# A change to a kernel

A Trainium2 kernel in Tile. Each change is traced through the code before it is run; then its result is given, and at the end why.

## The inputs

From the reference program:

~~~python
D_MODEL = 1024
BATCH = 1
SEQ = 2048
DEPTH = 2
MEM_LEN = 256
MIX_W = D_MODEL
GROUP_W = MIX_W // 4
N_FOX_HEADS = 4
N_SB_HEADS = 4
N_MLA_HEADS = 4
N_MEM_HEADS = 4
HEAD_DIM = GROUP_W // 4
MLA_Q_RANK = 256
MLA_KV_RANK = 128
MLA_NOPE = HEAD_DIM
MLA_ROPE = 32
MLA_V = GROUP_W // N_MLA_HEADS
ROPE_THETA = 10000.0
BLOCK_Q = 128
LN_EPS = 1e-5
RMS_EPS = 1e-6
FOX_FORGET_BIAS_INIT = 3.0
DEEPNORM_ALPHA = (2 * DEPTH) ** 0.25
DEEPNORM_BETA = (8 * DEPTH) ** -0.25
SPLIT_SIZES = (GROUP_W, GROUP_W, GROUP_W, N_FOX_HEADS,
               GROUP_W, GROUP_W, GROUP_W,
               MLA_Q_RANK, MLA_KV_RANK, MLA_ROPE,
               GROUP_W,
               MIX_W)
IN_COLS = sum(SPLIT_SIZES)
kernel_name = 'hybrid_fox_stickbreak_mla_memory_deepnorm'
_drawn_inputs = setup_inputs
def setup_inputs(seed: int = 0) -> dict:
    key = jax.random.key(seed)
    ks = jax.random.split(key, 18)
    f32 = jnp.float32
    nrm = lambda k, shape: jax.random.normal(k, shape, f32)
    return {
        'x': nrm(ks[0], (BATCH, SEQ, D_MODEL)),
        'mem': nrm(ks[1], (BATCH, MEM_LEN, D_MODEL)),
        'ln_in_g': 1.0 + 0.02 * nrm(ks[2], (D_MODEL,)),
        'ln_in_b': 0.02 * nrm(ks[3], (D_MODEL,)),
        'mem_ln_g': 1.0 + 0.02 * nrm(ks[4], (D_MODEL,)),
        'mem_ln_b': 0.02 * nrm(ks[5], (D_MODEL,)),
        'w_in': nrm(ks[6], (DEPTH, D_MODEL, IN_COLS)) * D_MODEL ** -0.5,
        'b_forget': FOX_FORGET_BIAS_INIT + 0.1 * nrm(ks[7], (DEPTH, N_FOX_HEADS)),
        'mla_q_norm_g': 1.0 + 0.02 * nrm(ks[8], (DEPTH, MLA_Q_RANK)),
        'w_mla_q_up': nrm(ks[9], (DEPTH, MLA_Q_RANK, N_MLA_HEADS * (MLA_NOPE + MLA_ROPE))) * MLA_Q_RANK ** -0.5,
        'mla_kv_norm_g': 1.0 + 0.02 * nrm(ks[10], (DEPTH, MLA_KV_RANK)),
        'w_mla_kv_up': nrm(ks[11], (DEPTH, MLA_KV_RANK, N_MLA_HEADS * (MLA_NOPE + MLA_V))) * MLA_KV_RANK ** -0.5,
        'w_mem_kv': nrm(ks[12], (DEPTH, D_MODEL, 2 * GROUP_W)) * D_MODEL ** -0.5,
        'w_out': nrm(ks[13], (DEPTH, MIX_W, D_MODEL)) * (MIX_W ** -0.5 * DEEPNORM_BETA),
        'ln_g': 1.0 + 0.02 * nrm(ks[14], (DEPTH, D_MODEL)),
        'ln_b': 0.02 * nrm(ks[15], (DEPTH, D_MODEL)),
    }
def setup_inputs(seed=0):
    import zlib
    import numpy as np
    out = dict(_drawn_inputs(seed))
    spreads = {}
    factors = {'mem': 3.798,
     'ln_in_g': 2.77,
     'ln_in_b': 2.906,
     'mem_ln_g': 8.0,
     'mem_ln_b': 8.0,
     'b_forget': 64.0,
     'mla_q_norm_g': 8.0,
     'w_mla_q_up': 3.846,
     'mla_kv_norm_g': 8.0,
     'w_mla_kv_up': 3.198,
     'w_mem_kv': 3.494}
    for name, (base, spread) in spreads.items():
        noise = np.random.default_rng([zlib.crc32(name.encode()), seed]).standard_normal(out[name].shape)
        drawn = base * np.exp(spread * noise) if base else spread * noise
        out[name] = __import__('jax').numpy.asarray(drawn.astype(out[name].dtype))
    for name, factor in factors.items():
        out[name] = (out[name] * factor).astype(out[name].dtype)
    return out
~~~

## The kernel

This version passes the check below. Parts that the changes do not touch are left out, as marked.

~~~python
import math
from contextlib import ExitStack
import concourse.bass as bass
import concourse.tile as tile
from concourse import bass_isa, mybir
from concourse.masks import make_identity
from concourse._compat import with_exitstack
F16 = mybir.dt.float16
BF16 = mybir.dt.bfloat16
F32 = mybir.dt.float32
I32 = mybir.dt.int32
AF = mybir.ActivationFunctionType
ALU = mybir.AluOpType
AX = mybir.AxisListType
D = 1024
S = 2048
DEPTH = 2
MEM = 256
P = 128
KC = D // P
NT = S // P
NCH = S // 512
LN_EPS = 1e-5
RMS_EPS = 1e-6
ALPHA = (2 * DEPTH) ** 0.25
HEAD_SCALE = 0.125
MLA_SCALE = 96.0 ** -0.5
EXPM = 0x7F800000
NEG = -1.0e38
C_Q = {"fox": 0, "sb": 772, "mem": 1956}
C_K = {"fox": 256, "sb": 1028}
C_V = {"fox": 512, "sb": 1284}
C_F, C_CQ, C_KR, C_G = 768, 1540, 1924, 2212
E20 = 2.0 ** -20
PAIRS = [("sb", 0), ("sb", 1), ("fox", 0), ("fox", 1), ("mla", 0), ("mla", 1), ("mem", 0), ("mem", 1)]
KCOF = {"fox": 0, "sb": 2, "mla": 4, "mem": 6}
@with_exitstack
def hybrid_kernel(ctx: ExitStack, tc: tile.TileContext, x, mem, ln_in_g, ln_in_b, mem_ln_g, mem_ln_b,
# ... lines 39 to 44 left out
    def pool(name, bufs, space=None):
        if space is None:
            return ctx.enter_context(tc.tile_pool(name=name, bufs=bufs))
        return ctx.enter_context(tc.tile_pool(name=name, bufs=bufs, space=space))
    cp = pool("cp", 1)
    hp = pool("hp", NCH)
    kp = pool("kp", 5)
    vp = pool("vp", 5)
    qp = pool("qp", 2)
    qrp = pool("qrp", 1)
    stp = pool("stp", 2)
    rawp = pool("rawp", 2)
    wp = pool("wp", 4)
    ptp = pool("ptp", 8)
    sbp = pool("sbp", 2)
    phl = pool("phl", 2)
    gp = pool("gp", 1)
    op = pool("op", 1)
    bigp = pool("bigp", 2)
    smp = pool("smp", 6)
    scp = pool("scp", 1)
    ps_s = pool("ps_s", 2, bass.MemoryType.PSUM)
    ps_o = pool("ps_o", 2, bass.MemoryType.PSUM)
    ps_p = pool("ps_p", 2, bass.MemoryType.PSUM)
    dr = pool("dr", 1, bass.MemoryType.DRAM)
    V, A, G, T = nc.vector, nc.scalar, nc.gpsimd, nc.tensor
    dma = nc.sync.dma_start
    dmaT = nc.sync.dma_start_transpose
    uid = [0]
    def nm(s):
        uid[0] += 1
        return f"{s}_{uid[0]}"
    id_bf = cp.tile([P, P], BF16, name="id_bf")
    make_identity(nc, id_bf)
    id_f = cp.tile([P, P], F32, name="id_f")
    make_identity(nc, id_f)
    masks = {}
    for kind, base in (("c", 0), ("s", -1)):
        m = cp.tile([P, P], BF16, name="mask_" + kind)
        G.memset(m, 0.0)
        G.affine_select(m, m, pattern=[[-1, P]], compare_op=ALU.is_ge, fill=NEG, base=base, channel_multiplier=1)
        masks[kind] = m
    one = cp.tile([P, 1], F32, name="one")
    V.memset(one, 1.0)
    sc_all = scp.tile([P, 400], F32, name="sc_all")
    sc_at = [0]
    def sc_tile(n=1):
        sc_at[0] += n
        assert sc_at[0] <= 400
        return sc_all[:, sc_at[0] - n:sc_at[0]]
    def pow2(bound, n=1):
        s, u = sc_tile(n), sc_tile(n)
        V.tensor_scalar(bound, bound, 2.0 ** -90, None, op0=ALU.max)
        V.tensor_scalar(s.bitcast(I32), bound.bitcast(I32), EXPM, EXPM, op0=ALU.bitwise_and, op1=ALU.bitwise_xor)
        V.tensor_scalar(u.bitcast(I32), bound.bitcast(I32), EXPM, None, op0=ALU.bitwise_and)
        V.tensor_scalar(s, s, 2.0 ** 13, None, op0=ALU.mult)
        V.tensor_scalar(u, u, 2.0 ** -14, None, op0=ALU.mult)
        return s, u
    def absmax(dst, src):
        V.tensor_reduce(dst, src, axis=AX.X, op=ALU.max, apply_absolute_value=True)
    def allmax(m, n):
        r = smp.tile([P, 8], F32, name=nm("am"), tag="sm")
        G.partition_all_reduce(r[:, :n], m[:, :n], P, bass_isa.ReduceOp.max)
        return r
    def split(hi, lo, src, s, eng=0):
        A.activation(hi, src, AF.Copy, scale=s)
        V.scalar_tensor_tensor(lo, src, s, hi, op0=ALU.mult, op1=ALU.subtract)
    def wprep(srcs, n=P):
        raws, res = [], []
        m = smp.tile([P, 8], F32, name=nm("wm"), tag="sm")
        for j, src in enumerate(srcs):
            r = rawp.tile([P, KC, n], F32, name=nm("raw"), tag="raw")
            dma(r, src.rearrange("(k p) n -> p k n", p=P))
            absmax(m[:, j:j + 1], r.rearrange("p k n -> p (k n)"))
            raws.append(r)
        if len(srcs) > 1:
            V.tensor_reduce(m[:, 7:8], m[:, :len(srcs)], axis=AX.X, op=ALU.max)
            b = allmax(m[:, 7:8], 1)
        else:
            b = allmax(m, 1)
        s, u = pow2(b[:, 0:1])
        for r in raws:
            w = wp.tile([P, 2, KC, n], F16, name=nm("w"), tag="w")
            split(w[:, 0], w[:, 1], r, s)
            res.append(w)
        return res, s, u
    def bound_gb(g, b, f):
        m = smp.tile([P, 8], F32, name=nm("gb"), tag="sm")
        absmax(m[:, 0:1], g)
        if b is None:
            V.tensor_scalar(m[:, 2:3], m[:, 0:1], f, None, op0=ALU.mult)
        else:
            absmax(m[:, 1:2], b)
            V.tensor_scalar(m[:, 2:3], m[:, 0:1], m[:, 1:2], f, op0=ALU.add, op1=ALU.mult)
        return pow2(m[:, 2:3])
    def rsqrt(v, n):
        y = smp.tile([P, 8], F32, name=nm("ry"), tag="sm")[:, :n]
        t = smp.tile([P, 8], F32, name=nm("rt"), tag="sm")[:, :n]
        V.tensor_scalar(y.bitcast(I32), v.bitcast(I32), 1, None, op0=ALU.logical_shift_right)
        V.tensor_scalar(y.bitcast(I32), y.bitcast(I32), -1.0, float(0x5F3759DF), op0=ALU.mult, op1=ALU.add)
        for _ in range(4):
            V.scalar_tensor_tensor(t, y, 0.5, y, op0=ALU.mult, op1=ALU.mult)
            V.tensor_tensor(t, t, v, op=ALU.mult)
            V.scalar_tensor_tensor(y, t, 1.5, y, op0=ALU.subtract, op1=ALU.mult)
        V.tensor_copy(v, y)
    def load_gb(g, b):
        t = bigp.tile([P, 2, D], F32, name=nm("gb"), tag="big")
        dma(t[:, 0], g.partition_broadcast(P))
        dma(t[:, 1], b.partition_broadcast(P))
        return t
    def layer_norm(xt, gb):
        st = smp.tile([P, 2, 6], F32, name=nm("bst"), tag="bst")
        xv = xt.rearrange("p (a f) -> p a f", a=2)
        for a in range(2):
            V.bn_stats(st[:, a], xv[:, a])
        mv = smp.tile([P, 8], F32, name=nm("mv"), tag="sm")
        V.bn_aggr(mv[:, 0:2], st)
        V.tensor_scalar(mv[:, 2:3], mv[:, 1:2], LN_EPS, None, op0=ALU.add)
        rsqrt(mv[:, 2:3], 1)
        V.tensor_scalar(xt, xt, mv[:, 0:1], mv[:, 2:3], op0=ALU.subtract, op1=ALU.mult)
        G.tensor_tensor(xt, xt, gb[:, 0], op=ALU.mult)
        V.tensor_tensor(xt, xt, gb[:, 1], op=ALU.add)
    def to_T(xt, s, dst_hi, dst_lo):
        h = phl.tile([P, 2, D], F16, name=nm("hl"), tag="phl")
        split(h[:, 0], h[:, 1], xt, s)
        dmaT(dst_hi, h[:, 0])
        dmaT(dst_lo, h[:, 1])
    def mm3(ps, lw, rw, first=True, last=True):
        n = len(lw)
        for k in range(n):
            (lh, ll), (rh, rl) = lw[k], rw[k]
            T.matmul(ps, lh, rh, start=(first and k == 0), stop=False)
            T.matmul(ps, lh, rl, start=False, stop=False)
            T.matmul(ps, ll, rh, start=False, stop=(last and k == n - 1))
    def hilo(ps, s, rows=P, n=512):
        t = stp.tile([P, 2, 512], F16, name=nm("hilo"), tag="hilo")
        A.activation(t[:rows, 0, :n], ps, AF.Copy, scale=s)
        V.scalar_tensor_tensor(t[:rows, 1, :n], ps, s, t[:rows, 0, :n], op0=ALU.mult, op1=ALU.subtract)
        return t
    def k_stack(t, dst, n):
        for h in range(2):
            for a in range(2):
                dma(dst[a * 64:(a + 1) * 64, h, :n], t[h * 64:(h + 1) * 64, a, :n])
    def q_stack(t, dst):
        for h in range(2):
            dma(dst[0:64, h], t[h * 64:(h + 1) * 64])
            dma(dst[64:128, h, 0], t[h * 64:(h + 1) * 64, 1])
            dma(dst[64:128, h, 1], t[h * 64:(h + 1) * 64, 0])
    memTd = dr.tile([P, 2, KC, MEM], F16, name="memTd")
    def mem_prologue():
        gb = load_gb(mem_ln_g, mem_ln_b)
        s, u = bound_gb(gb[:, 0], gb[:, 1], 32.0)
        mt = [ptp.tile([P, KC, MEM], F16, name=nm("memT"), tag="pt") for _ in range(2)]
        for t in range(2):
            xt = rawp.tile([P, D], F32, name=nm("mx"), tag="raw")
            dma(xt, mem[t * P:(t + 1) * P])
            layer_norm(xt, gb)
            to_T(xt, s, mt[0][:, :, t * P:(t + 1) * P], mt[1][:, :, t * P:(t + 1) * P])
        for a in range(2):
            dma(memTd[:, a], mt[a])
        return s, u
    def scores(kind, h, i, b, qs, ks, qr, kr):
        n = min(1024, (i + 1) * P - 1024 * b)
        ps = ps_s.tile([P, 1024], F32, name=nm("s"), tag="s")
# ... lines 209 to 224 left out
        return ps, n
    def emit_T(hl, n, pt, j):
        for a in range(2):
            dmaT(pt[a][:, 0:n // P, j, :], hl[:, a, :n])
    def softmax_tile(kind, h, i, j, qs, ks, qr, kr, fb, sc, nsc, pts):
        sm = smp.tile([P, 8], F32, name=nm("sm"), tag="sm")
        sbt = sbp.tile([P, S], F32, name=nm("sb"), tag="sb")
# ... lines 232 to 248 left out
        for b in range(nb):
            n = min(1024, n_all - 1024 * b)
            src = sbt[:, b * 1024:b * 1024 + n]
            hl = phl.tile([P, 2, 1024], F16, name=nm("hl"), tag="phl")
# ... lines 253 to 255 left out
    def stick_tile(h, i, j, qs, ks, sc, nsc, pts):
        nb = i // 8 + 1
        carry = None
        for b in range(nb - 1, -1, -1):
            ps, n = scores("sb", h, i, b, qs, ks, None, None)
            at = sbp.tile([P, 2, 1024], F32, name=nm("sg"), tag="sb")
            A.activation(at[:, 1, :n], ps[:, :n], AF.Sigmoid, scale=nsc)
            A.activation(at[:, 0, :n], ps[:, :n], AF.Sigmoid, scale=sc)
            keep, w = at[:, 1, :n], at[:, 0, :n]
            V.tensor_tensor_scan(keep[:, ::-1], keep[:, ::-1], keep[:, ::-1],
                                 1.0 if carry is None else carry, op0=ALU.mult, op1=ALU.bypass)
            if carry is None:
                V.tensor_scalar(w[:, n - 1:n], w[:, n - 1:n], 2.0 ** 15, None, op0=ALU.mult)
            else:
                V.tensor_scalar(w[:, n - 1:n], w[:, n - 1:n], carry, 2.0 ** 15, op0=ALU.mult, op1=ALU.mult)
            V.scalar_tensor_tensor(w[:, :n - 1], w[:, :n - 1], 2.0 ** 15, keep[:, 1:n], op0=ALU.mult, op1=ALU.mult)
            if b:
                ct = smp.tile([P, 8], F32, name=nm("cy"), tag="sm")
                V.tensor_copy(ct[:, 0:1], keep[:, 0:1])
                carry = ct[:, 0:1]
            hl = phl.tile([P, 2, 1024], F16, name=nm("hl"), tag="phl")
            G.tensor_scalar(hl[:, 0, :n], w, 1.0, 1.0, op0=ALU.mult, op1=ALU.mult)
            V.tensor_tensor(hl[:, 1, :n], w, hl[:, 0, :n], op=ALU.subtract)
            emit_T(hl, n, pts[b], j)
    def gate_out(o_ps, ncol, og, h):
        tmp = op.tile([64, 512], F32, name=nm("ot"), tag="ot")
        A.copy(tmp[:, :ncol], o_ps[64:128, :ncol])
        V.tensor_tensor(og[h * 64:(h + 1) * 64, :ncol], o_ps[0:64, :ncol], tmp[:, :ncol], op=ALU.add)
    def emit_g(og, sg, ncol, dst):
        V.scalar_tensor_tensor(og[:, :ncol], og[:, :ncol], 2.0 ** -30, sg, op0=ALU.mult, op1=ALU.mult)
        gh = op.tile([P, 2, 512], F16, name=nm("gh"), tag="gh")
        A.copy(gh[:, 0, :ncol], og[:, :ncol])
        V.tensor_tensor(gh[:, 1, :ncol], og[:, :ncol], gh[:, 0, :ncol], op=ALU.subtract)
        dma(dst, gh[:, :, :ncol])
    def layer(l, hT, s_h, u_h, s_m, u_m, ah):
        gd = dr.tile([KC, P, 2, S], F16, name=f"gd{l}")
        qd = dr.tile([2, P, 2, S], F16, name=f"qd{l}")
        kd = dr.tile([2, P, 2, S], F16, name=f"kd{l}")
        rd = dr.tile([2, 64, 2, S], F16, name=f"rd{l}")
        vd = dr.tile([2, NCH, P, 4, 2, P], F16, name=f"vd{l}")
        krd = dr.tile([P, NT, P], F16, name=f"krd{l}")
        fd = dr.tile([4, S], F32, name=f"fd{l}")
        U_G = sc_tile(8)
        W = w_in[l]
        info = {}
        def hops(c, kcs=range(KC)):
            return [(hT[c][:, 0, k, :], hT[c][:, 1, k, :]) for k in kcs]
        def htile(c, t):
            return [(hT[c][:, 0, k, t * P:(t + 1) * P], hT[c][:, 1, k, t * P:(t + 1) * P]) for k in range(KC)]
        def wops(w):
            return [(w[:, 0, k], w[:, 1, k]) for k in range(KC)]
        def S_of(s, u, s_x, u_x):
            S_, U_ = sc_tile(), sc_tile()
            V.tensor_scalar(S_, s, s_x, E20, op0=ALU.mult, op1=ALU.mult)
            V.tensor_scalar(U_, u, u_x, 2.0 ** 20, op0=ALU.mult, op1=ALU.mult)
            return S_, U_
        def latent():
            gqk = bigp.tile([P, 3, P], F32, name=nm("gqk"), tag="big")
            dma(gqk[:, 0:2].rearrange("p a b -> p (a b)"), mla_q_norm_g[l].partition_broadcast(P))
            dma(gqk[:, 2], mla_kv_norm_g[l].partition_broadcast(P))
            s_cq, u_cq = bound_gb(gqk[:, 0:2].rearrange("p a b -> p (a b)"), None, 16.0)
            s_ck, u_ck = bound_gb(gqk[:, 2], None, 16.0)
            V.tensor_scalar(gqk[:, 0:2], gqk[:, 0:2], s_cq, None, op0=ALU.mult)
            V.tensor_scalar(gqk[:, 2], gqk[:, 2], s_ck, None, op0=ALU.mult)
            (w1, w2), s1, u1 = wprep([W[:, C_CQ:C_CQ + P], W[:, C_CQ + P:C_CQ + 2 * P]])
            (w3,), s3, u3 = wprep([W[:, C_CQ + 2 * P:C_CQ + 3 * P]])
            rawt = rawp.tile([P, KC, 36], F32, name=nm("raw"), tag="raw")
            dma(rawt[:, :, 0:32], W[:, C_KR:C_KR + 32].rearrange("(k p) n -> p k n", p=P))
            dma(rawt[:, :, 32:36], W[:, C_F:C_F + 4].rearrange("(k p) n -> p k n", p=P))
            m = smp.tile([P, 8], F32, name=nm("wm"), tag="sm")
# ... lines 326 to 328 left out
            wsm = qrp.tile([P, 2, 800], F16, name=nm("wsm"), tag="qr")
# ... lines 330 to 335 left out
            u_f = sc_tile()
            V.tensor_scalar(u_f, u4, u_h, None, op0=ALU.mult)
            rq = rawp.tile([P, 2, 4, 96], F32, name=nm("raw"), tag="raw")
            dma(rq, w_mla_q_up[l].rearrange("(k p) (h d) -> p k h d", p=P, d=96))
            m = smp.tile([P, 8], F32, name=nm("wm"), tag="sm")
            absmax(m[:, 0:1], rq.rearrange("p k h d -> p (k h d)"))
            b = allmax(m, 1)
            s5, u5 = pow2(b[:, 0:1])
            wq = bigp.tile([P, 2, 2, 2, 256], F16, name=nm("wq"), tag="big")
            for k in range(2):
                for p in range(2):
                    for src, dst in (
                        (rq[:, k, 2 * p:2 * p + 2, 0:64], lambda a: wq[:, a, k, p, 0:128].rearrange("q (h d) -> q h d", h=2)),
                        (rq[:, k, 2 * p:2 * p + 2, 64:96], lambda a: wq[:, a, k, p, 128:192].rearrange("q (h d) -> q h d", h=2)),
                        (rq[:, k, 2 * p:2 * p + 2, 80:96], lambda a: wq[:, a, k, p, 192:256].rearrange("q (h d) -> q h d", h=2)[:, :, 0:16]),
                        (rq[:, k, 2 * p:2 * p + 2, 64:80], lambda a: wq[:, a, k, p, 192:256].rearrange("q (h d) -> q h d", h=2)[:, :, 16:32]),
                    ):
                        split(dst(0), dst(1), src, s5)
            rk = rawp.tile([P, 4, 2, 64], F32, name=nm("raw"), tag="raw")
            dma(rk, w_mla_kv_up[l].rearrange("p (h t d) -> p h t d", h=4, t=2))
            m = smp.tile([P, 8], F32, name=nm("wm"), tag="sm")
# ... lines 357 to 365 left out
            V.tensor_tensor(S_c, S_kn, S_kr, op=ALU.min)
            V.tensor_scalar(a_n, S_c, U_kn, E20, op0=ALU.mult, op1=ALU.mult)
            V.tensor_scalar(a_r, S_c, U_kr, E20, op0=ALU.mult, op1=ALU.mult)
            V.tensor_tensor(sc, U_kn, U_kr, op=ALU.max)
            V.tensor_scalar(sc, sc, U_q, MLA_SCALE, op0=ALU.mult, op1=ALU.mult)
            V.tensor_scalar(nsc, sc, -1.0, None, op0=ALU.mult)
            info["mla"] = (sc, nsc)
            info["mla_v"] = U_kn
            f_all = sbp.tile([4, S], F32, name=nm("fall"), tag="sb")
            for c in range(NCH):
                raw = sbp.tile([P, 4, 420], F32, name=nm("craw"), tag="sb")
                ss = smp.tile([P, 8], F32, name=nm("ss"), tag="sm")
                junk = phl.tile([P, 256], F32, name=nm("junk"), tag="phl")
                for t in range(4):
                    ps = ps_p.tile([P, 512], F32, name=nm("pl"), tag="p")
# ... lines 381 to 393 left out
                cT = [ptp.tile([P, 4, 3, P], F16, name=nm("cT"), tag="pt") for _ in range(2)]
                for t in range(4):
# ... lines 396 to 399 left out
                    hl = phl.tile([P, 2, 384], F16, name=nm("chl"), tag="phl")
# ... lines 401 to 404 left out
                kt = phl.tile([P, 4, P], F16, name=nm("krt"), tag="phl")
                x1, x2 = raw[:, :, 384:400], raw[:, :, 400:416]
                cst = op.tile([P, 2, 4, 16], F32, name=nm("cst"), tag="cst")
# ... lines 408 to 410 left out
                rt = stp.tile([P, 4, 4, 16], F32, name=nm("rrt"), tag="hilo")
# ... lines 412 to 422 left out
                krT = phl.tile([P, 4, P], F16, name=nm("krT"), tag="phl")
                dmaT(krT, kt.rearrange("p t d -> p (t d)"))
                dma(krd[:, 4 * c:4 * c + 4], krT)
                pf = ps_p.tile([P, 512], F32, name=nm("pf"), tag="p")
                for t in range(4):
                    T.transpose(pf[0:4, t * P:(t + 1) * P], raw[:, t, 416:420], id_f)
                A.activation(f_all[:, c * 512:(c + 1) * 512], pf[0:4], AF.Copy, scale=u_f[0:4])
                cs = rawp.tile([P, 512], F32, name=nm("cs"), tag="raw")
                dma(cs, cs_d[:, c * 512:(c + 1) * 512])
                def crow(b):
                    return cT[0][:, :, b, :], cT[1][:, :, b, :]
                for p in range(2):
                    ps = ps_p.tile([P, 512], F32, name=nm("pq"), tag="p")
                    mm3(ps, [(wq[:, 0, k, p, 0:128], wq[:, 1, k, p, 0:128]) for k in range(2)], [crow(0), crow(1)])
                    t = hilo(ps, E20)
                    dma(qd[p, :, :, c * 512:(c + 1) * 512], t)
                    ps = ps_p.tile([P, 512], F32, name=nm("pr"), tag="p")
                    mm3(ps, [(wq[:, 0, k, p, 128:256], wq[:, 1, k, p, 128:256]) for k in range(2)], [crow(0), crow(1)])
                    r1 = op.tile([64, 512], F32, name=nm("r1"), tag="og")
                    r2 = op.tile([64, 512], F32, name=nm("r2"), tag="ot")
# ... lines 443 to 447 left out
                    ps = ps_p.tile([P, 512], F32, name=nm("pk"), tag="p")
# ... lines 449 to 451 left out
                    ps = ps_p.tile([P, 512], F32, name=nm("pv"), tag="p")
                    for t4 in range(4):
                        mm3(ps[:, t4 * P:(t4 + 1) * P], [(cT[0][:, t4, 2], cT[1][:, t4, 2])],
                            [tuple(wk[:, a, 1, 2 * p:2 * p + 2].rearrange("q h d -> q (h d)") for a in range(2))])
                    vt = v_evac(ps)
                    dma(vd[p, c], vt)
            bf = scp.tile([4, 1], F32, name=nm("bf"), tag=nm("bf"))
            dma(bf, b_forget[l].rearrange("(h o) -> h o", o=1))
            A.activation(f_all, f_all, AF.Identity, bias=bf)
            t = sbp.tile([4, S], F32, name=nm("ft"), tag="sb")
            A.activation(t, f_all, AF.Abs)
            A.activation(t, t, AF.Exp, scale=-1.0)
            A.activation(t, t, AF.Ln, bias=1.0)
            V.scalar_tensor_tensor(f_all, f_all, 0.0, t, op0=ALU.min, op1=ALU.subtract)
            V.tensor_tensor_scan(f_all, f_all, f_all, 0.0, op0=ALU.add, op1=ALU.bypass)
            dma(fd, f_all)
        def v_evac(ps):
            vt = vp.tile([P, 4, 2, P], F16, name=nm("v"), tag="v")
            src = ps.rearrange("p (a d) -> p a d", d=64)
            dv = vt.rearrange("p t h d -> p (t h) d")
            A.activation(dv[:, :, 0:64], src, AF.Copy, scale=E20)
            V.scalar_tensor_tensor(dv[:, :, 64:128], src, E20, dv[:, :, 0:64], op0=ALU.mult, op1=ALU.subtract)
            return vt
        def pair(kind, p):
            kc = KCOF[kind] + p
            ks, vs = [], []
            (wg,), sgw, ugw = wprep([W[:, C_G + kc * P:C_G + (kc + 1) * P]])
            S_g, U_g = S_of(sgw, ugw, s_h, u_h)
            u_g = sc_tile()
            V.tensor_scalar(u_g, ugw, u_h, None, op0=ALU.mult)
            fb = [None, None]
            kr = None
            if kind == "mla":
                sc, nsc = info["mla"]
                U_v = info["mla_v"]
                kr = bigp.tile([P, NT, P], F16, name=nm("kr"), tag="big")
                dma(kr, krd)
            else:
                (wq,), sq, uq = wprep([W[:, C_Q[kind] + p * P:C_Q[kind] + (p + 1) * P]])
                S_q, U_q = S_of(sq, uq, s_h, u_h)
                if kind == "mem":
                    (wk,), sk, uk = wprep([w_mem_kv[l][:, p * P:(p + 1) * P]])
                    (wv,), sv, uv = wprep([w_mem_kv[l][:, 256 + p * P:256 + (p + 1) * P]])
                    sx, ux = s_m, u_m
                else:
                    (wk,), sk, uk = wprep([W[:, C_K[kind] + p * P:C_K[kind] + (p + 1) * P]])
                    (wv,), sv, uv = wprep([W[:, C_V[kind] + p * P:C_V[kind] + (p + 1) * P]])
                    sx, ux = s_h, u_h
                S_k, U_k = S_of(sk, uk, sx, ux)
                S_v, U_v = S_of(sv, uv, sx, ux)
                sc, nsc = sc_tile(), sc_tile()
                V.tensor_scalar(sc, U_q, U_k, HEAD_SCALE, op0=ALU.mult, op1=ALU.mult)
                V.tensor_scalar(nsc, sc, -1.0, None, op0=ALU.mult)
            V.tensor_scalar(U_G[:, kc:kc + 1], U_v, U_g, 2.0 ** 15, op0=ALU.mult, op1=ALU.mult)
            if kind == "fox":
                isc = sc_tile()
                V.tensor_scalar(isc, S_q, S_k, -8.0, op0=ALU.mult, op1=ALU.mult)
                for h in range(2):
                    f = bigp.tile([P, S], F32, name=nm("fb"), tag="big")
                    dma(f, fd[2 * p + h:2 * p + h + 1, :].partition_broadcast(P))
                    V.tensor_scalar(f, f, isc, None, op0=ALU.mult)
                    fb[h] = f
            if kind == "mem":
                mT = [ptp.tile([P, KC, MEM], F16, name=nm("memT"), tag="pt") for _ in range(2)]
# ... lines 516 to 518 left out
                ps = ps_p.tile([P, 512], F32, name=nm("pk"), tag="p")
                mm3(ps[:, :MEM], wops(wk), mo)
                t = hilo(ps[:, :MEM], E20, n=MEM)
                km = kp.tile([P, 2, 512], F16, name=nm("k"), tag="k")
                k_stack(t, km, MEM)
                vm = vp.tile([P, 4, 2, P], F16, name=nm("v"), tag="v")
                ps = ps_p.tile([P, 512], F32, name=nm("pv"), tag="p")
                for t in range(2):
                    mm3(ps[:, t * P:(t + 1) * P], [(a[:, t * P:(t + 1) * P], b[:, t * P:(t + 1) * P]) for a, b in mo], wops(wv))
                src = ps[:, :256].rearrange("p (a d) -> p a d", d=64)
                dv = vm.rearrange("p t h d -> p (t h) d")[:, 0:4]
                A.activation(dv[:, :, 0:64], src, AF.Copy, scale=E20)
                V.scalar_tensor_tensor(dv[:, :, 64:128], src, E20, dv[:, :, 0:64], op0=ALU.mult, op1=ALU.subtract)
            for c in range(NCH):
                qs = qp.tile([P, 2, 2, 512], F16, name=nm("q"), tag="q")
                qr = None
                if kind == "mla":
                    sl = slice(c * 512, (c + 1) * 512)
                    kst = kp.tile([P, 2, 512], F16, name=nm("k"), tag="k")
                    qr = qrp.tile([P, 2, 512], F16, name=nm("qr"), tag="qr")
# ... lines 539 to 547 left out
                    vt = vp.tile([P, 4, 2, P], F16, name=nm("v"), tag="v")
# ... lines 549 to 551 left out
                else:
                    if kind != "mem":
                        ps = ps_p.tile([P, 512], F32, name=nm("pk"), tag="p")
                        mm3(ps, wops(wk), hops(c))
                        t = hilo(ps, E20)
                        kst = kp.tile([P, 2, 512], F16, name=nm("k"), tag="k")
                        k_stack(t, kst, 512)
                        ks.append(kst)
                    ps = ps_p.tile([P, 512], F32, name=nm("pq"), tag="p")
                    mm3(ps, wops(wq), hops(c))
                    t = hilo(ps, E20)
                    q_stack(t, qs)
                    if kind != "mem":
                        ps = ps_p.tile([P, 512], F32, name=nm("pv"), tag="p")
                        for t in range(4):
                            mm3(ps[:, t * P:(t + 1) * P], htile(c, t), wops(wv))
                        vs.append(v_evac(ps))
                ps = ps_p.tile([P, 512], F32, name=nm("pg"), tag="p")
                mm3(ps, wops(wg), hops(c))
                sgm = stp.tile([P, 512], F32, name=nm("sgm"), tag="hilo")
                A.activation(sgm, ps, AF.Sigmoid, scale=u_g)
                sg = gp.tile([P, 512], F32, name=nm("sg"), tag="sg")
                V.scalar_tensor_tensor(sg, ps, E20, sgm, op0=ALU.mult, op1=ALU.mult)
                if kind == "mem":
                    og = op.tile([P, 512], F32, name=nm("og"), tag="og")
                    for h in range(2):
                        ps = ps_s.tile([P, 1024], F32, name=nm("s"), tag="s")
# ... lines 579 to 583 left out
                        sm = smp.tile([P, 16], F32, name=nm("smm"), tag="smm")
                        V.tensor_reduce(sm[:, 0:4], psv, axis=AX.X, op=ALU.max)
                        V.tensor_scalar(sm[:, 4:8], sm[:, 0:4], nsc, None, op0=ALU.mult)
                        pe = sbp.tile([P, 4, MEM], F32, name=nm("pe"), tag="sb")
# ... lines 588 to 592 left out
                        hl = phl.tile([P, 2, 1024], F16, name=nm("hl"), tag="phl")
                        for j in range(4):
                            G.tensor_scalar(hl[:, 0, j * MEM:(j + 1) * MEM], pe[:, j], sm[:, 12 + j:13 + j], 1.0, op0=ALU.mult, op1=ALU.mult)
                            V.scalar_tensor_tensor(hl[:, 1, j * MEM:(j + 1) * MEM], pe[:, j], sm[:, 12 + j:13 + j],
                                                   hl[:, 0, j * MEM:(j + 1) * MEM], op0=ALU.mult, op1=ALU.subtract)
                        pt = [ptp.tile([P, 4, 2, P], F16, name=nm("pt"), tag="pt") for _ in range(2)]
                        for a in range(2):
                            dmaT(pt[a].rearrange("p j k q -> p (j k) q"), hl[:, a])
                        o = ps_o.tile([P, 512], F32, name=nm("o"), tag="o")
                        for n, (a, k) in enumerate(((0, 0), (1, 0), (1, 1), (0, 1))):
                            m = 64 if a else 128
                            T.matmul(o[0:m], vm[:, k, h, 0:m], pt[a][:, :, k, :], start=(n == 0), stop=(n == 3))
                        gate_out(o, 512, og, h)
                    emit_g(og, sg, 512, gd[kc, :, :, c * 512:(c + 1) * 512])
                    continue
                for g in (2 * c, 2 * c + 1):
                    og = op.tile([P, 512], F32, name=nm("og"), tag="og")
                    nb = (2 * g + 1) // 8 + 1
                    for h in range(2):
                        pts = [[ptp.tile([P, 8, 2, P], F16, name=nm("pt"), tag="pt") for _ in range(2)] for _ in range(nb)]
                        for j in range(2):
                            i = 2 * g + j
                            if kind == "sb":
                                stick_tile(h, i, j, qs, ks, sc, nsc, pts)
                            else:
                                softmax_tile(kind, h, i, j, qs, ks, qr, kr, fb[h], sc, nsc, pts)
                        o = ps_o.tile([P, 512], F32, name=nm("o"), tag="o")
                        nk = 2 * g + 2
                        seq = [(0, 0)] + [(1, k) for k in range(nk)] + [(0, k) for k in range(1, nk)]
                        for n, (a, k) in enumerate(seq):
                            j0 = 0 if k <= 2 * g else 1
                            m = 64 if a else 128
                            T.matmul(o[0:m, j0 * P:256], vs[k // 4][:, k % 4, h, 0:m],
                                     pts[k // 8][a][:, k % 8, j0:, :].rearrange("p j q -> p (j q)"),
                                     start=(n == 0), stop=(n == len(seq) - 1))
                        gate_out(o, 256, og, h)
                    emit_g(og, sg[:, (g % 2) * 256:(g % 2 + 1) * 256], 256, gd[kc, :, :, g * 256:(g + 1) * 256])
        for idx, (kind, p) in enumerate(PAIRS):
            if idx == 1:
                latent()
            pair(kind, p)
        gb = load_gb(ln_g[l], ln_b[l])
        last = l == DEPTH - 1
        if not last:
            s_n, u_n = bound_gb(gb[:, 0], gb[:, 1], 32.0)
        mx = smp.tile([P, 8], F32, name=nm("wm"), tag="sm")
        for k in range(KC):
            r = rawp.tile([P, D], F32, name=nm("raw"), tag="raw")
            dma(r, w_out[l][k * P:(k + 1) * P, :])
            absmax(mx[:, k:k + 1], r)
        V.tensor_tensor(mx, mx, U_G, op=ALU.mult)
        V.tensor_reduce(mx[:, 0:1], mx, axis=AX.X, op=ALU.max)
        b = allmax(mx, 1)
        s_o, u_o = pow2(b[:, 0:1])
        fk = sc_tile(8)
        V.tensor_scalar(fk, U_G, s_o, None, op0=ALU.mult)
        wo = []
        for k in range(KC):
            r = rawp.tile([P, D], F32, name=nm("raw"), tag="raw")
            dma(r, w_out[l][k * P:(k + 1) * P, :])
            w = ptp.tile([P, 2, D], F16, name=nm("wo"), tag="pt")
            split(w[:, 0], w[:, 1], r, fk[:, k:k + 1])
            wo.append(w)
        hTn = None
        ahn = None
        if not last:
            hTn = [None] * NCH
            ahn = dr.tile([S, D], F32, name=f"ah{l + 1}")
        for c2 in range(8):
            gc = sbp.tile([P, KC, 2, 256], F16, name=nm("gc"), tag="sb")
            for a in range(2):
                dma(gc[:, :, a], gd[:, :, a, c2 * 256:(c2 + 1) * 256].rearrange("k p t -> p k t"))
            for t in range(2):
                tt = c2 * 2 + t
                ps = ps_s.tile([P, 1024], F32, name=nm("y"), tag="s")
# ... lines 668 to 673 left out
                yt = rawp.tile([P, D], F32, name=nm("yt"), tag="raw")
# ... lines 675 to 684 left out
    def finish_h(yt, tt, s, hTn, ahn):
        c, j = tt // 4, tt % 4
        if j == 0:
            hTn[c] = hp.tile([P, 2, KC, 512], F16, name=nm("hT"), tag="hT")
        to_T(yt, s, hTn[c][:, 0, :, j * P:(j + 1) * P], hTn[c][:, 1, :, j * P:(j + 1) * P])
        A.mul(yt, yt, ALPHA)
        dma(ahn[tt * P:(tt + 1) * P, :], yt)
    gb = load_gb(ln_in_g, ln_in_b)
    s_h, u_h = bound_gb(gb[:, 0], gb[:, 1], 32.0)
    hT = [None] * NCH
    ah = dr.tile([S, D], F32, name="ah0")
    for tt in range(NT):
        xt = rawp.tile([P, D], F32, name=nm("xt"), tag="raw")
# ... lines 698 to 705 left out
_INS = ['x', 'mem', 'ln_in_g', 'ln_in_b', 'mem_ln_g', 'mem_ln_b', 'w_in', 'b_forget', 'mla_q_norm_g',
        'w_mla_q_up', 'mla_kv_norm_g', 'w_mla_kv_up', 'w_mem_kv', 'w_out', 'ln_g', 'ln_b']
_OUTS = [((1, 2048, 1024), 'float32')]
def _rope_tables():
    import numpy as np
    half = 16
    inv = (10000.0 ** (-np.arange(half) / half)).astype(np.float32)
    ang = np.arange(S, dtype=np.float32)[:, None] * inv[None, :]
    cos = np.cos(ang.astype(np.float64)).astype(np.float32)
    sin = np.sin(ang.astype(np.float64)).astype(np.float32)
    tok = lambda a: np.ascontiguousarray(a.reshape(NT, P, half).transpose(1, 0, 2))
    c2 = np.concatenate([cos, cos], axis=1).T
    s2 = np.concatenate([-sin, sin], axis=1).T
    return tok(cos), tok(sin), np.ascontiguousarray(np.concatenate([c2, c2, s2, s2], axis=0))
def kernel(**inputs):
# ... lines 721 to 729 left out
    for name, a in named:
        arrays[name] = a
        args.append(nc.dram_tensor(name, a.shape, _mybir.dt.from_np(a.dtype), kind="ExternalInput").ap())
    for i, (shape, dtype) in enumerate(_OUTS):
        dt = _mybir.dt.from_np(_np.dtype(dtype))
        args.append(nc.dram_tensor(f"out_{i}_dram", shape, dt, kind="ExternalOutput").ap())
# ... lines 736 to 741 left out
~~~

## The check

Each version is built for the chip and then run in the instruction-level simulator with its race detector on. The run must end, and the outputs must be finite and agree with the reference within bounds. A version can fail by a data race, a semaphore race, a deadlock, NaN or inf, wrong values, a read of memory that it has not written, or a refusal by the build. The simulator fills memory that was never written with NaN and refuses most reads of bytes that still belong to an earlier tile. Tile gives a tile its slot at its first write; tiles of one tag take their slots in the order in which the code first writes them, while other ready work may be reordered; a deadlock over slots is found when the kernel is built.

## Change 1, to the kernel above

~~~diff
--- before.py
+++ after.py
@@ -52,15 +52,14 @@
     vp = pool("vp", 5)
     qp = pool("qp", 2)
     qrp = pool("qrp", 1)
-    stp = pool("stp", 2)
+    stp = pool("stp", 3)
     rawp = pool("rawp", 2)
     wp = pool("wp", 4)
-    ptp = pool("ptp", 8)
-    sbp = pool("sbp", 2)
+    ptp = pool("ptp", 7)
+    sbp = pool("sbp", 4)
     phl = pool("phl", 2)
-    gp = pool("gp", 1)
+    gp = pool("gp", 2)
     op = pool("op", 1)
-    bigp = pool("bigp", 2)
     smp = pool("smp", 6)
     scp = pool("scp", 1)
     ps_s = pool("ps_s", 2, bass.MemoryType.PSUM)
@@ -148,7 +147,7 @@
             V.scalar_tensor_tensor(y, t, 1.5, y, op0=ALU.subtract, op1=ALU.mult)
         V.tensor_copy(v, y)
     def load_gb(g, b):
-        t = bigp.tile([P, 2, D], F32, name=nm("gb"), tag="big")
+        t = sbp.tile([P, 2, D], F32, name=nm("gb"), tag="sb")
         dma(t[:, 0], g.partition_broadcast(P))
         dma(t[:, 1], b.partition_broadcast(P))
         return t
@@ -161,9 +160,8 @@
         V.bn_aggr(mv[:, 0:2], st)
         V.tensor_scalar(mv[:, 2:3], mv[:, 1:2], LN_EPS, None, op0=ALU.add)
         rsqrt(mv[:, 2:3], 1)
-        V.tensor_scalar(xt, xt, mv[:, 0:1], mv[:, 2:3], op0=ALU.subtract, op1=ALU.mult)
-        G.tensor_tensor(xt, xt, gb[:, 0], op=ALU.mult)
-        V.tensor_tensor(xt, xt, gb[:, 1], op=ALU.add)
+        V.scalar_tensor_tensor(xt, xt, mv[:, 0:1], gb[:, 0], op0=ALU.subtract, op1=ALU.mult)
+        V.scalar_tensor_tensor(xt, xt, mv[:, 2:3], gb[:, 1], op0=ALU.mult, op1=ALU.add)
     def to_T(xt, s, dst_hi, dst_lo):
         h = phl.tile([P, 2, D], F16, name=nm("hl"), tag="phl")
         split(h[:, 0], h[:, 1], xt, s)
@@ -264,28 +262,26 @@
             keep, w = at[:, 1, :n], at[:, 0, :n]
             V.tensor_tensor_scan(keep[:, ::-1], keep[:, ::-1], keep[:, ::-1],
                                  1.0 if carry is None else carry, op0=ALU.mult, op1=ALU.bypass)
-            if carry is None:
-                V.tensor_scalar(w[:, n - 1:n], w[:, n - 1:n], 2.0 ** 15, None, op0=ALU.mult)
-            else:
-                V.tensor_scalar(w[:, n - 1:n], w[:, n - 1:n], carry, 2.0 ** 15, op0=ALU.mult, op1=ALU.mult)
-            V.scalar_tensor_tensor(w[:, :n - 1], w[:, :n - 1], 2.0 ** 15, keep[:, 1:n], op0=ALU.mult, op1=ALU.mult)
+            if carry is not None:
+                G.tensor_scalar(w[:, n - 1:n], w[:, n - 1:n], carry, 1.0, op0=ALU.mult, op1=ALU.mult)
+            G.tensor_tensor(w[:, :n - 1], w[:, :n - 1], keep[:, 1:n], op=ALU.mult)
             if b:
                 ct = smp.tile([P, 8], F32, name=nm("cy"), tag="sm")
                 V.tensor_copy(ct[:, 0:1], keep[:, 0:1])
                 carry = ct[:, 0:1]
             hl = phl.tile([P, 2, 1024], F16, name=nm("hl"), tag="phl")
-            G.tensor_scalar(hl[:, 0, :n], w, 1.0, 1.0, op0=ALU.mult, op1=ALU.mult)
-            V.tensor_tensor(hl[:, 1, :n], w, hl[:, 0, :n], op=ALU.subtract)
+            A.activation(hl[:, 0, :n], w, AF.Copy, scale=2.0 ** 15)
+            V.scalar_tensor_tensor(hl[:, 1, :n], w, 2.0 ** 15, hl[:, 0, :n], op0=ALU.mult, op1=ALU.subtract)
             emit_T(hl, n, pts[b], j)
     def gate_out(o_ps, ncol, og, h):
         tmp = op.tile([64, 512], F32, name=nm("ot"), tag="ot")
         A.copy(tmp[:, :ncol], o_ps[64:128, :ncol])
         V.tensor_tensor(og[h * 64:(h + 1) * 64, :ncol], o_ps[0:64, :ncol], tmp[:, :ncol], op=ALU.add)
     def emit_g(og, sg, ncol, dst):
-        V.scalar_tensor_tensor(og[:, :ncol], og[:, :ncol], 2.0 ** -30, sg, op0=ALU.mult, op1=ALU.mult)
+        G.tensor_tensor(og[:, :ncol], og[:, :ncol], sg, op=ALU.mult)
         gh = op.tile([P, 2, 512], F16, name=nm("gh"), tag="gh")
         A.copy(gh[:, 0, :ncol], og[:, :ncol])
-        V.tensor_tensor(gh[:, 1, :ncol], og[:, :ncol], gh[:, 0, :ncol], op=ALU.subtract)
+        G.tensor_tensor(gh[:, 1, :ncol], og[:, :ncol], gh[:, 0, :ncol], op=ALU.subtract)
         dma(dst, gh[:, :, :ncol])
     def layer(l, hT, s_h, u_h, s_m, u_m, ah):
         gd = dr.tile([KC, P, 2, S], F16, name=f"gd{l}")
@@ -295,6 +291,8 @@
         vd = dr.tile([2, NCH, P, 4, 2, P], F16, name=f"vd{l}")
         krd = dr.tile([P, NT, P], F16, name=f"krd{l}")
         fd = dr.tile([4, S], F32, name=f"fd{l}")
+        fld = dr.tile([4, S], F32, name=f"fld{l}")
+        sgd = dr.tile([KC, P, S], F32, name=f"sgd{l}")
         U_G = sc_tile(8)
         W = w_in[l]
         info = {}
@@ -310,7 +308,8 @@
             V.tensor_scalar(U_, u, u_x, 2.0 ** 20, op0=ALU.mult, op1=ALU.mult)
             return S_, U_
         def latent():
-            gqk = bigp.tile([P, 3, P], F32, name=nm("gqk"), tag="big")
+            lat = sbp.tile([P, S], F32, name=nm("lat"), tag="sb")
+            gqk = lat[:, 1024:1024 + 384].rearrange("p (a b) -> p a b", a=3)
             dma(gqk[:, 0:2].rearrange("p a b -> p (a b)"), mla_q_norm_g[l].partition_broadcast(P))
             dma(gqk[:, 2], mla_kv_norm_g[l].partition_broadcast(P))
             s_cq, u_cq = bound_gb(gqk[:, 0:2].rearrange("p a b -> p (a b)"), None, 16.0)
@@ -341,7 +340,7 @@
             absmax(m[:, 0:1], rq.rearrange("p k h d -> p (k h d)"))
             b = allmax(m, 1)
             s5, u5 = pow2(b[:, 0:1])
-            wq = bigp.tile([P, 2, 2, 2, 256], F16, name=nm("wq"), tag="big")
+            wq = lat.bitcast(F16)[:, 0:2048].rearrange("p (a k c n) -> p a k c n", a=2, k=2, c=2)
             for k in range(2):
                 for p in range(2):
                     for src, dst in (
@@ -371,7 +370,6 @@
             V.tensor_scalar(nsc, sc, -1.0, None, op0=ALU.mult)
             info["mla"] = (sc, nsc)
             info["mla_v"] = U_kn
-            f_all = sbp.tile([4, S], F32, name=nm("fall"), tag="sb")
             for c in range(NCH):
                 raw = sbp.tile([P, 4, 420], F32, name=nm("craw"), tag="sb")
                 ss = smp.tile([P, 8], F32, name=nm("ss"), tag="sm")
@@ -426,7 +424,9 @@
                 pf = ps_p.tile([P, 512], F32, name=nm("pf"), tag="p")
                 for t in range(4):
                     T.transpose(pf[0:4, t * P:(t + 1) * P], raw[:, t, 416:420], id_f)
-                A.activation(f_all[:, c * 512:(c + 1) * 512], pf[0:4], AF.Copy, scale=u_f[0:4])
+                fl = stp.tile([4, 512], F32, name=nm("fl"), tag="hilo")
+                A.activation(fl, pf[0:4], AF.Copy, scale=u_f[0:4])
+                dma(fld[:, c * 512:(c + 1) * 512], fl)
                 cs = rawp.tile([P, 512], F32, name=nm("cs"), tag="raw")
                 dma(cs, cs_d[:, c * 512:(c + 1) * 512])
                 def crow(b):
@@ -455,6 +455,16 @@
                             [tuple(wk[:, a, 1, 2 * p:2 * p + 2].rearrange("q h d -> q (h d)") for a in range(2))])
                     vt = v_evac(ps)
                     dma(vd[p, c], vt)
+        def v_evac(ps):
+            vt = vp.tile([P, 4, 2, P], F16, name=nm("v"), tag="v")
+            src = ps.rearrange("p (a d) -> p a d", d=64)
+            dv = vt.rearrange("p t h d -> p (t h) d")
+            A.activation(dv[:, :, 0:64], src, AF.Copy, scale=E20)
+            V.scalar_tensor_tensor(dv[:, :, 64:128], src, E20, dv[:, :, 0:64], op0=ALU.mult, op1=ALU.subtract)
+            return vt
+        def forget():
+            f_all = sbp.tile([4, S], F32, name=nm("fall"), tag="sb")
+            dma(f_all, fld)
             bf = scp.tile([4, 1], F32, name=nm("bf"), tag=nm("bf"))
             dma(bf, b_forget[l].rearrange("(h o) -> h o", o=1))
             A.activation(f_all, f_all, AF.Identity, bias=bf)
@@ -465,26 +475,28 @@
             V.scalar_tensor_tensor(f_all, f_all, 0.0, t, op0=ALU.min, op1=ALU.subtract)
             V.tensor_tensor_scan(f_all, f_all, f_all, 0.0, op0=ALU.add, op1=ALU.bypass)
             dma(fd, f_all)
-        def v_evac(ps):
-            vt = vp.tile([P, 4, 2, P], F16, name=nm("v"), tag="v")
-            src = ps.rearrange("p (a d) -> p a d", d=64)
-            dv = vt.rearrange("p t h d -> p (t h) d")
-            A.activation(dv[:, :, 0:64], src, AF.Copy, scale=E20)
-            V.scalar_tensor_tensor(dv[:, :, 64:128], src, E20, dv[:, :, 0:64], op0=ALU.mult, op1=ALU.subtract)
-            return vt
+        U_g, U_V = [None] * KC, [None] * KC
+        def gate(kc):
+            (wg,), sgw, ugw = wprep([W[:, C_G + kc * P:C_G + (kc + 1) * P]])
+            U_g[kc] = S_of(sgw, ugw, s_h, u_h)[1]
+            u_g = sc_tile()
+            V.tensor_scalar(u_g, ugw, u_h, None, op0=ALU.mult)
+            for c in range(NCH):
+                ps = ps_p.tile([P, 512], F32, name=nm("pg"), tag="p")
+                mm3(ps, wops(wg), hops(c))
+                sgm = stp.tile([P, 512], F32, name=nm("sgm"), tag="hilo")
+                A.activation(sgm, ps, AF.Sigmoid, scale=u_g)
+                V.scalar_tensor_tensor(sgm, ps, 2.0 ** -50, sgm, op0=ALU.mult, op1=ALU.mult)
+                dma(sgd[kc, :, c * 512:(c + 1) * 512], sgm)
         def pair(kind, p):
             kc = KCOF[kind] + p
             ks, vs = [], []
-            (wg,), sgw, ugw = wprep([W[:, C_G + kc * P:C_G + (kc + 1) * P]])
-            S_g, U_g = S_of(sgw, ugw, s_h, u_h)
-            u_g = sc_tile()
-            V.tensor_scalar(u_g, ugw, u_h, None, op0=ALU.mult)
             fb = [None, None]
             kr = None
             if kind == "mla":
                 sc, nsc = info["mla"]
                 U_v = info["mla_v"]
-                kr = bigp.tile([P, NT, P], F16, name=nm("kr"), tag="big")
+                kr = sbp.tile([P, NT, P], F16, name=nm("kr"), tag="sb")
                 dma(kr, krd)
             else:
                 (wq,), sq, uq = wprep([W[:, C_Q[kind] + p * P:C_Q[kind] + (p + 1) * P]])
@@ -502,12 +514,15 @@
                 sc, nsc = sc_tile(), sc_tile()
                 V.tensor_scalar(sc, U_q, U_k, HEAD_SCALE, op0=ALU.mult, op1=ALU.mult)
                 V.tensor_scalar(nsc, sc, -1.0, None, op0=ALU.mult)
-            V.tensor_scalar(U_G[:, kc:kc + 1], U_v, U_g, 2.0 ** 15, op0=ALU.mult, op1=ALU.mult)
+            U_V[kc] = U_v
             if kind == "fox":
                 isc = sc_tile()
                 V.tensor_scalar(isc, S_q, S_k, -8.0, op0=ALU.mult, op1=ALU.mult)
+                if p == 0:
+                    forget()
+                    info["fb"] = [sbp.tile([P, S], F32, name=nm("fb"), tag="sb") for _ in range(2)]
                 for h in range(2):
-                    f = bigp.tile([P, S], F32, name=nm("fb"), tag="big")
+                    f = info["fb"][h]
                     dma(f, fd[2 * p + h:2 * p + h + 1, :].partition_broadcast(P))
                     V.tensor_scalar(f, f, isc, None, op0=ALU.mult)
                     fb[h] = f
@@ -566,12 +581,8 @@
                         for t in range(4):
                             mm3(ps[:, t * P:(t + 1) * P], htile(c, t), wops(wv))
                         vs.append(v_evac(ps))
-                ps = ps_p.tile([P, 512], F32, name=nm("pg"), tag="p")
-                mm3(ps, wops(wg), hops(c))
-                sgm = stp.tile([P, 512], F32, name=nm("sgm"), tag="hilo")
-                A.activation(sgm, ps, AF.Sigmoid, scale=u_g)
                 sg = gp.tile([P, 512], F32, name=nm("sg"), tag="sg")
-                V.scalar_tensor_tensor(sg, ps, E20, sgm, op0=ALU.mult, op1=ALU.mult)
+                dma(sg, sgd[kc, :, c * 512:(c + 1) * 512])
                 if kind == "mem":
                     og = op.tile([P, 512], F32, name=nm("og"), tag="og")
                     for h in range(2):
@@ -600,8 +611,8 @@
                             dmaT(pt[a].rearrange("p j k q -> p (j k) q"), hl[:, a])
                         o = ps_o.tile([P, 512], F32, name=nm("o"), tag="o")
                         for n, (a, k) in enumerate(((0, 0), (1, 0), (1, 1), (0, 1))):
-                            m = 64 if a else 128
-                            T.matmul(o[0:m], vm[:, k, h, 0:m], pt[a][:, :, k, :], start=(n == 0), stop=(n == 3))
+                            r0, r1 = (64 * k, 64 * k + 64) if a else (0, 128)
+                            T.matmul(o[r0:r1], vm[:, k, h, 0:r1 - r0], pt[a][:, :, k, :], start=(n == 0), stop=(n == 3))
                         gate_out(o, 512, og, h)
                     emit_g(og, sg, 512, gd[kc, :, :, c * 512:(c + 1) * 512])
                     continue
@@ -621,16 +632,21 @@
                         seq = [(0, 0)] + [(1, k) for k in range(nk)] + [(0, k) for k in range(1, nk)]
                         for n, (a, k) in enumerate(seq):
                             j0 = 0 if k <= 2 * g else 1
-                            m = 64 if a else 128
-                            T.matmul(o[0:m, j0 * P:256], vs[k // 4][:, k % 4, h, 0:m],
+                            r0, r1 = (64 * (k % 2), 64 * (k % 2) + 64) if a else (0, 128)
+                            T.matmul(o[r0:r1, j0 * P:256], vs[k // 4][:, k % 4, h, 0:r1 - r0],
                                      pts[k // 8][a][:, k % 8, j0:, :].rearrange("p j q -> p (j q)"),
                                      start=(n == 0), stop=(n == len(seq) - 1))
                         gate_out(o, 256, og, h)
                     emit_g(og, sg[:, (g % 2) * 256:(g % 2 + 1) * 256], 256, gd[kc, :, :, g * 256:(g + 1) * 256])
         for idx, (kind, p) in enumerate(PAIRS):
             if idx == 1:
+                for kc in range(KC):
+                    gate(kc)
+            if idx == 2:
                 latent()
             pair(kind, p)
+        for kc in range(KC):
+            V.tensor_scalar(U_G[:, kc:kc + 1], U_V[kc], U_g[kc], 2.0 ** 15, op0=ALU.mult, op1=ALU.mult)
         gb = load_gb(ln_g[l], ln_b[l])
         last = l == DEPTH - 1
         if not last:
~~~

### Trace

1. The diff, in order.
 - Pools: `stp` 2→3, `ptp` 8→7, `sbp` 2→4, `gp` 1→2, `bigp` removed.
 - `load_gb`: now takes a tag "sb" slot.
 - `layer_norm`: three ops become two on the vector engine.
 - `stick_tile`: the products move to GpSimd, and the 2^15 factor moves into the split.
 - `emit_g`: two ops move to GpSimd, and 2^-30 leaves.
 - `layer`: new DRAM tiles `fld`, `sgd`.
 - `latent`: `gqk` and `wq` become views of `lat`; `f_all` leaves through `fl`/`fld`.
 - `forget()`, `gate(kc)`: new functions; `v_evac` moves.
 - `pair`: gate work removed, `U_V` kept, `kr` and `fb` in tag "sb", `sg` loaded from `sgd`.
 - PV matmuls: correction rows alternate between 0-63 and 64-127.
 - Pair loop: gates at idx 1, `latent` at idx 2; `U_G` filled afterwards.

2. Space. `hilo` is 2×512×2 = 2 KiB, so +2. One "pt" tile is 8×2×128×2 = 4 KiB, so −4. One "sb" tile is 2048×4 = 8 KiB, so +16. `sg` is 2 KiB, so +2. "big" was two 8 KiB slots, so −16. The net is 0, so the change fits where the earlier version fitted.

3. `layer_norm`: (x − mean)·g, then ·rstd + b. This equals the old ((x − mean)·rstd)·g + b up to rounding. The scalars are [P,1] columns of `mv`, and all operands are in SBUF.

4. `stick_tile`. The last column is sigmoid·carry, or sigmoid alone on the first block; the others are w·keep[1:n]. The 2^15 now enters through `A.activation(hl[:, 0, :n], w, AF.Copy, scale=2.0 ** 15)` and again in the subtraction, so hi + lo is still 2^15·w. GpSimd reads only SBUF views of `at` and the carry column of `ct`, which is legal; PSUM is not involved.

5. `emit_g` scale. Formerly og·2^-30·(ps·2^-20·sigmoid). Now `sgm` holds ps·2^-50·sigmoid and og is multiplied by it, the same product. `og`, `sg` and `gh` are in SBUF, so GpSimd may read them.

6. `latent` views. `lat` has 2048 fp32 columns. `wq` takes fp16 columns 0:2048, bytes 0-4095; `gqk` takes fp32 columns 1024:1408, bytes 4096-5631. They are disjoint, and 2·2·2·256 = 2048 matches the view's shape.

7. PV rows. Does a correction into rows 64-127 hit stale bits? The first matmul is (0, 0) with m = 128 and start, over columns 0:256, so all four quadrants have their bits cleared and then set. By the Trainium skill's PSUM page, a later matmul without the clearing flag then adds. A correction at k odd lands in 64-127 with M = 64; `gate_out` sums the halves, so the total is unchanged.

8. Tag "sb" with four slots. At fox p = 0, `forget` uses `f_all` and `t`, both dead after `dma(fd, f_all)`; two `fb` tiles then stay live through fox p = 1, leaving two for `sbt`. With `kr` live, three remain. In `latent`, `lat` is live and `raw` takes another. In the epilogue, `gb` holds one and `gc` cycles through three. No cycle appears here.

9. `forget` input: `fld` receives all four 512-column pieces in `latent` at idx 2, and the read happens in `pair("fox", 0)`, also idx 2 but later. The write comes first.

10. `sgd`: who writes it before its first read? At idx 0 neither `if` is taken, so `pair("sb", 0)` runs at once. Its c = 0 trip issues `dma(sg, sgd[kc, :, c * 512:(c + 1) * 512])` with kc = KCOF["sb"] + 0 = 2. `gate(2)` is called only under `if idx == 1`, after that pair has been traced. All four chunks of sgd[2] are therefore read ahead of their write in code order; Tile would take the later `gate` DMA as a write after a read. In layer 1 `sgd1` is a fresh tile with the same order. This is a real fault: an unwritten DRAM read, if the program reaches the simulator.

11. Tag "pt" with seven slots. In the pair body, block counts run to nb = 2, so one head holds 2·2 = 4 tiles; seven allow that. "mem" holds two `mT` and then two `pt` per head. `latent` holds two `cT`. None needs more than seven.

12. The output projection also uses this tag: `w = ptp.tile([P, 2, D], F16, name=nm("wo"), tag="pt")` inside `for k in range(KC)`, followed by `wo.append(w)`. KC = 1024/128 = 8, so eight tiles. wo[0] to wo[6] take the seven slots once the pairs' tiles are released. wo[7] is first written by its `split` and needs an eighth, which only the release of one of wo[0..6] can give.

13. Can one be released before wo[7] is written? The consumers are in the loop `for c2 in range(8)` / `for t in range(2)`, in lines left out (668 to 673), which the diff does not alter. The printed structure builds the full list before the loop, and each of the 16 token tiles sums over all eight contraction chunks into a `ps` tile. So wo[0] is last read at tt = 15, while tt = 0 already needs wo[7]. TensorE takes its matmuls in program order, and `ps_s` has two slots, so tt = 15 cannot overtake tt = 0. The chain is: wo[7]'s split → release of an earlier wo → matmuls at tt = 15 → completion of tt = 0 → wo[7]. It closes on itself. With eight slots the list fitted exactly.

14. Weighing. The `U_G` loop follows all pairs and all gates, so its operands exist. Two faults stand. The cycle over tag "pt" holds on every schedule and is found when the kernel is built, before any simulated instruction; the unwritten `sgd` read would be seen in simulation, unless the builder itself objects to a read of a tile ahead of its first write, which the printed code does not settle. The forecast is a slot deadlock at build, with the early `sgd` read as the alternative.

Verdict before the run: it deadlocks (chance of passing: 2 in 100).

### Result

The version deadlocked.

~~~text
DeadlockException: Deadlock detected!
Tile cst_3333_23632 (needed by I-23633, InstDMACopy from kernel.py::406) is waiting for a slot of tag 'cst' of pool 'op' (bufs=1); all of that tag's slots are held by cst_3291_23046.
Tile gc_2471_16625 (needed by I-16626, InstDMACopy from kernel.py::680) is waiting for a slot of tag 'sb' of pool 'sbp' (bufs=4); all of that tag's slots are held by gb_2396_16022, gc_2424_16110, gc_2440_16282, gc_2455_16453.
Tile sg_2674_18441 (needed by I-18442, InstDMACopy from kernel.py::585) is waiting for a slot of tag 'sg' of pool 'gp' (bufs=2); all of that tag's slots are held by sg_2568_17709, sg_2621_18051.
Tile wo_2423_16106 (needed by I-16107, InstActivation from kernel.py::109) is waiting for a slot of tag 'pt' of pool 'ptp' (bufs=7); all of that tag's slots are held by wo_2409_16071, wo_2411_16076, wo_2413_16081, wo_2415_16086, wo_2417_16091, wo_2419_16096, wo_2421_16101.
Tile y_2441_16285 (needed by I-16286, InstMatmult from kernel.py::687) is waiting for a slot of tag 's' of pool 'ps_s' (bufs=2); all of that tag's slots are held by y_2425_16113, y_2433_16198.
Tile yt_2434_16247 (needed by I-16248, InstDMACopy from kernel.py::691) is waiting for a slot of tag 'raw' of pool 'rawp' (bufs=2); all of that tag's slots are held by raw_2422_16104, yt_2426_16162.
If the tiles on a line above must be live at the same time, raise bufs= for their tag or give some of them another tag.
  line 752, in kernel: with _tile.TileContext(nc) as tc:
~~~

## Trying a fix

Steps 12 and 13: `wo_2423` is wo[7], and wo_2409 to wo_2421 hold all seven "pt" slots; the other lines wait behind it. Tag "w" has idle slots of the same 4 KiB, so `ptp` can stay at 7. Step 10's early `sgd` read needs the gates moved before `pair`.

~~~diff
--- before.py
+++ after.py
@@ -640,5 +640,5 @@
                     emit_g(og, sg[:, (g % 2) * 256:(g % 2 + 1) * 256], 256, gd[kc, :, :, g * 256:(g + 1) * 256])
         for idx, (kind, p) in enumerate(PAIRS):
-            if idx == 1:
+            if idx == 0:
                 for kc in range(KC):
                     gate(kc)
@@ -667,5 +667,6 @@
             r = rawp.tile([P, D], F32, name=nm("raw"), tag="raw")
             dma(r, w_out[l][k * P:(k + 1) * P, :])
-            w = ptp.tile([P, 2, D], F16, name=nm("wo"), tag="pt")
+            wo_pool, wo_tag = (wp, "w") if k == KC - 1 else (ptp, "pt")
+            w = wo_pool.tile([P, 2, D], F16, name=nm("wo"), tag=wo_tag)
             split(w[:, 0], w[:, 1], r, fk[:, k:k + 1])
             wo.append(w)
~~~

Seven wo tiles fit "pt" and the eighth takes one of four "w" slots, idle once the last pair's projections end; the next layer's weights come later in code order. No space is added. Every `sgd` chunk is now written before its load, and gates hold one "w" slot each. The remaining risk is a fault the deadlock hid, such as the shared "sb" tag, the products on GpSimd or the PV rows 64-127. A pass is likely. Chance of passing: 81 in 100.

The patched version passed the check.

The run confirms that the slot deadlock is gone and that nothing it hid fails the check; the patched version was not run on a chip. The patch cures both faults. It gives up the change's start of `pair("sb", 0)` ahead of all gates, though only `gate(2)` had to move. No run tested either hunk alone, so the message confirms only the `wo` hunk's cause.

## Why change 1 failed

Tiles of one tag that must live together need as many slots, by the message and the code. In the kernel before change 1, `ptp = pool("ptp", 8)` gave the eight `wo` tiles exactly enough.

For step 10's read, the rule is the check's: memory must be written before it is read, and Tile takes the order from the code. Before the change, `sg` was computed inside the pair, so no load could come too early.

On a chip. The build stops while the instructions are being ordered, so no program exists and nothing reaches a chip.

The trace in hindsight. The forecast was right, and by the real cause: steps 12 and 13 decided it. One premise of step 13 does not hold: Tile did not keep the matmuls in the order of the code. The second token tile's y_2433 holds a slot, and the message shows that a `y` tile is first written by a matmul, so one of its matmuls was placed before the first token tile's sum could end. The two slots of `ps_s` are enough for step 13's conclusion, which stands.

Step 13's sum over all chunks rests on left-out lines; the message agrees with it.

Step 14's open doubt whether the builder objects to the early read is settled by the message only as far as the scheduling got. Its `kernel.py::585` is `dma(sg, sgd[kc, :, c * 512:(c + 1) * 512])`, named only as waiting for a slot of tag "sg". The `gc` tiles of the first layer's output projection already hold slots, and their load reads `gd` over all chunks, the one from `pair("sb", 0)` included. So early loads of `sgd` had been placed without an objection. What the simulator would have done with it was not run, since the patched version calls every `gate(kc)` before the first pair.

To carry over. When a change lowers a pool's bufs, count every loop that draws on that tag, unchanged code far from the edit included, and compare the largest set of tiles kept alive together with the new number.
